# A change to a kernel

A Trainium2 kernel in Tile for eight cores. Each change is traced through the code before it is run; then its result is given, and at the end why.

## The inputs

From the reference program:

~~~python
D_MODEL = 1024
BATCH = 1
SEQ = 256
DEPTH = 2
N_MIXERS = 2
HEAD_DIM = 64
MIX_WIDTH = D_MODEL
MEM_HEADS = 4
MEM_WIDTH = MEM_HEADS * HEAD_DIM
TOK_WIDTH = MIX_WIDTH - MEM_WIDTH
MEM_LEN = 256
S5_GROUP_CH = 16
S5_GROUPS = TOK_WIDTH // S5_GROUP_CH
S5_STATE = 64
DT_MIN = 0.001
DT_MAX = 0.1
MOBA_HEADS = TOK_WIDTH // HEAD_DIM
MOBA_BLOCK = 256
MOBA_TOPK = 3
Q_CHUNK = 32
FFN_HIDDEN = -(-(8 * D_MODEL) // (3 * 256)) * 256
N_S5_LAYERS = (DEPTH + 1) // 2
N_MOBA_LAYERS = DEPTH // 2
RMS_EPS = 1e-6
NEG_INF = -1e30
kernel_name = "hybrid_s5_moba_memory_trunk"
~~~

The reference program's inputs, by name, type and shape, before any split over the cores:

~~~text
x: bfloat16 [1, 256, 1024]
mem: bfloat16 [1, 256, 1024]
mem_norm_g: bfloat16 [1024]
w_mem_kv: bfloat16 [1024, 512]
mix_norm_g: bfloat16 [2, 1024]
s5_w_in: bfloat16 [1, 1024, 1024]
s5_lambda_re: bfloat16 [1, 48, 64]
s5_lambda_im: bfloat16 [1, 48, 64]
s5_log_dt: bfloat16 [1, 48]
s5_b_re: bfloat16 [1, 48, 64, 16]
s5_b_im: bfloat16 [1, 48, 64, 16]
s5_c_re: bfloat16 [1, 48, 16, 64]
s5_c_im: bfloat16 [1, 48, 16, 64]
s5_d: bfloat16 [1, 768]
s5_w_glu: bfloat16 [1, 768, 768]
s5_b_glu: bfloat16 [1, 768]
moba_w_in: bfloat16 [1, 1024, 2560]
w_out: bfloat16 [2, 1024, 1024]
ffn_norm_g: bfloat16 [2, 1024]
w_gate: bfloat16 [2, 1024, 2816]
w_up: bfloat16 [2, 1024, 2816]
w_down: bfloat16 [2, 2816, 1024]
final_norm_g: bfloat16 [1024]
~~~

## The kernel

This version passes the check below. Parts that the changes do not touch are left out, as marked.

~~~python
import numpy as np
import concourse.bass as bass
import concourse.tile as tile
from concourse import mybir
from concourse.masks import make_identity
BF = mybir.dt.bfloat16
F16 = mybir.dt.float16
F32 = mybir.dt.float32
ALU = mybir.AluOpType
ACTF = mybir.ActivationFunctionType
AX = mybir.AxisListType
ET = mybir.EngineType
ALL = ("core_a", "core_b", "hbm")
GROUPS = [list(range(8))]
EPS = 1e-6
MAGIC = 12582912.0
TWO_PI = 6.283185307179586
HT = ((0, 128), (128, 128), (256, 96))
def input_shard_spec():
    return {
        "mem": (None, ALL, None),
        "s5_lambda_re": (None, ALL, None),
        "s5_lambda_im": (None, ALL, None),
        "s5_log_dt": (None, ALL),
        "s5_b_re": (None, ALL, None, None),
        "s5_b_im": (None, ALL, None, None),
        "s5_c_re": (None, ALL, None, None),
        "s5_c_im": (None, ALL, None, None),
        "s5_d": (None, ALL),
        "s5_w_glu": (None, None, ALL),
        "s5_b_glu": (None, ALL),
        "w_out": (None, None, ALL),
        "ffn_norm_g": (None, ALL),
        "w_gate": (None, None, ALL),
        "w_up": (None, None, ALL),
        "w_down": (None, ALL, None),
    }
def _core_table():
    slopes = 2.0 ** (-8.0 * (np.arange(12) + 1) / 12)
    t = np.zeros((8, 202), np.float32)
    for c in range(8):
        h0 = c + c // 2
        t[c, 0:2] = slopes[h0:h0 + 2]
        t[c, 2 + c] = 1.0
        na = 64 if c % 2 == 0 else 32
        t[c, 10:10 + na] = 1.0
        t[c, 106 + na:202] = 1.0
    return t
def _lane_table():
    p = np.arange(128)
    tok = 4 * (p % 32) + p // 32
    t = np.zeros((128, 320 + 256), np.float32)
    for q in range(4):
        t[p, 64 * q + 4 * (4 * (p % 4) + (p % 16) // 4) + q] = 1.0
    t[:, 256:320] = (p[:, None] // 4) == (p[None, :64] // 4)
    d = tok[:, None] - tok[None, :]
    t[:, 320:448] = 128 + d
    t[:, 448:576] = np.where(d >= 0, d, 1e30)
    return t
def kernel(tc, ins, outs):
    nc = tc.nc
    V, A, P, T, S = nc.vector, nc.scalar, nc.gpsimd, nc.tensor, nc.sync
# ... lines 63 to 67 left out
    def after(dma, ins_):
        if ins_ is not None:
            tc.add_manual_dep(dma.ins, ins_.ins.name, mybir.DependencyInfo(mybir.DependencyClass.Sync, mybir.DependencyReason.DATA), reason="load pacing")
        return dma
# ... lines 72 to 76 left out
    ):
        def sb(shape, dt, name):
            return sp.tile(shape, dt, name=name)
        def rot(shape, dt, tag, bufs=2):
            return rp.tile(shape, dt, name=tag, tag=tag, bufs=bufs)
        def ps_mm(shape, name, dt=F32):
            return pp.tile(shape, dt, name=name, tag="mm", bufs=4)
        def ps_tp(shape, name, dt=BF):
            return pp.tile(shape, dt, name=name, tag="tp", bufs=2)
        warm = sb([128, 1], F32, "warm")
        V.memset(warm[:], 0.0)
        A.activation(warm[:], warm[:], ACTF.Exp)
        jk = pp.tile([128, 512], F32, name="jk", tag="jk", bufs=1)
        fill = wp.tile([128, 512], BF, name="fill")
        V.memset(fill[:], 0.0)
        def busy(n):
            for _ in range(n):
                T.matmul(jk[:], fill[:, 0:128], fill[:], start=True, stop=True)
        def ps_sm(shape, name, dt=F32):
            return pp.tile(shape, dt, name=name, tag="sm", bufs=1)
        def kcols(w, start, n):
            return w.rearrange("(k p) n -> p k n", p=128)[:, :, bass.ds(start, n)]
# ... lines 99 to 105 left out
        bc = sb([128, 2, 3, 16], BF, "bc")
        cc = sb([96, 2, 2, 64], BF, "cc")
        d_t = sb([32, 3], BF, "d_t")
        bglu = sb([96, 1], BF, "bglu")
        gfr = sb([4, 256], BF, "gfr")
        win = wp.tile([128, 8, 160], BF, name="win")
        wkv = wp.tile([128, 8, 96], BF, name="wkv")
        wglu = wp.tile([96, 8, 96], BF, name="wglu")
        wo = [wp.tile([128, 8, 128], BF, name=f"wo{l}") for l in range(2)]
        wgu = [wp.tile([128, 8, 2, 352], BF, name=f"wgu{l}") for l in range(2)]
        wd = [wp.tile([128, 3, 1024], BF, name=f"wd{l}") for l in range(2)]
        ctab = wp.tile([128, 202], F32, name="ctab")
        lane = wp.tile([128, 576], F32, name="lane")
        wmo = wp.tile([128, 8, 416], BF, name="wmo")
        gfin = wp.tile([64, 256], F32, name="gfin")
# ... lines 121 to 123 left out
        A.dma_start(out=ldt[:], in_=ins["s5_log_dt"][0].rearrange("(a b) -> b a", b=2))
        A.dma_start(out=prow[0:3, :], in_=ins["s5_lambda_re"][0].rearrange("(a b) p -> a (b p)", b=2))
        A.dma_start(out=prow[3:6, :], in_=ins["s5_lambda_im"][0].rearrange("(a b) p -> a (b p)", b=2))
        A.dma_start(out=xm[32:64, :], in_=mem)
        S.dma_start(out=win[:, :, 0:96], in_=kcols(ins["s5_w_in"][0], pid * 96, 96))
        for ri, sfx in enumerate(("re", "im")):
            S.dma_start(out=bc[:, ri], in_=ins["s5_b_" + sfx][0].rearrange("(a b) p c -> (b p) a c", b=2))
        for ri, sfx in enumerate(("re", "im")):
            S.dma_start(out=cc[:, ri, 0, :], in_=ins["s5_c_" + sfx][0].rearrange("g c p -> (g c) p"))
        S.dma_start(out=ctab[:], in_=core_tab[bass.ds(pid, 1), :].to_broadcast([128, 202]))
        tail = []
        def paced(dep, out_, in_):
            d = S.dma_start(out=out_, in_=in_)
            after(d, dep)
            if len(tail) >= 6:
                after(d, tail[-6])
            tail.append(d)
        def load_mem(dep):
            paced(dep, win[:, :, 96:160], kcols(ins["s5_w_in"][0], (pid // 2) * 64 + 768, 64))
            paced(dep, wkv[:, :, 0:64], kcols(ins["w_mem_kv"], (pid // 2) * 64, 64))
            paced(dep, wkv[:, :, 64:96], kcols(ins["w_mem_kv"], pid * 32 + 256, 32))
            paced(dep, bglu[:], ins["s5_b_glu"].rearrange("o n -> n o"))
            paced(dep, wglu[:], ins["s5_w_glu"][0].rearrange("(k p) n -> p k n", p=96))
            for h in range(2):
                paced(dep, xo[:, h, :], x[128 * h:128 * h + 128, bass.ds(pid * 128, 128)].rearrange("(c j) n -> j c n", j=4))
        def load_wo(dep, l):
            paced(dep, wo[l][0:96, 0:4], ins["w_out"][l, 0:384].rearrange("(k p) n -> p k n", p=96))
            paced(dep, wo[l][0:96, 4:8], ins["w_out"][l, 384:768].rearrange("(k p) n -> p k n", p=96))
            paced(dep, wo[l][96:128], ins["w_out"][l, 768:1024].rearrange("(k p) n -> p k n", p=32))
        def load_gu(dep, l, i):
            for q in range(4):
                paced(dep, wgu[l][:, 2 * q:2 * q + 2, i, :], ins[("w_gate", "w_up")[i]][l].rearrange("(k p) n -> p k n", p=128)[:, 2 * q:2 * q + 2, :])
        def load_wd(dep, l):
            for j in range(2):
                paced(dep, wd[l][:, j, :], ins["w_down"][l, 128 * j:128 * j + 128, :])
            paced(dep, wd[l][0:96, 2, :], ins["w_down"][l, 256:352, :])
        def load_tabs(dep):
            paced(dep, lane[:], lane_tab[:, :])
            paced(dep, gfr[:], ins["final_norm_g"].rearrange("(q n) -> q n", q=4))
        mw = ins["moba_w_in"][0]
        def load_mo(dep):
            for o, n, st in ((0, 128, (pid + pid // 2) * 64), (128, 128, (pid + pid // 2) * 64 + 768),
                             (256, 96, pid * 96 + 1536), (352, 64, (pid // 2) * 64 + 2304)):
                for q in range(2):
                    paced(dep, wmo[:, 4 * q:4 * q + 4, o:o + n], kcols(mw, st, n)[:, 4 * q:4 * q + 4, :])
        ident = wp.tile([128, 128], BF, name="ident")
        make_identity(nc, ident[:])
        ntab = wp.tile([128, 73], F32, name="ntab")
# ... lines 172 to 174 left out
        P.dma_start(out=grow2[:], in_=ins["mem_norm_g"].rearrange("(k p) -> k p", p=128))
        P.dma_start(out=grow3[:], in_=ins["ffn_norm_g"][:, :])
        P.dma_start(out=d_t[:], in_=ins["s5_d"][0].rearrange("(a q) -> q a", a=3))
        gm = wp.tile([128, 2], F32, name="gm")
# ... lines 179 to 181 left out
        ones1 = wp.tile([128, 1], BF, name="ones1")
        V.memset(ones1[:], 1.0)
        mhalf = wp.tile([128, 2], F32, name="mhalf")
# ... lines 185 to 192 left out
        sel2 = wp.tile([2, 128], BF, name="sel2")
        V.tensor_copy(sel2[:].rearrange("p (b q) -> p b q", b=2), ident[0:2, 0:2].unsqueeze(2).to_broadcast([2, 2, 64]))
        sel4 = wp.tile([4, 64], BF, name="sel4")
        V.tensor_copy(sel4[:].rearrange("p (b q) -> p b q", q=4), ident[0:4, 0:4].unsqueeze(1).to_broadcast([4, 16, 4]))
        identh = wp.tile([128, 128], F16, name="identh")
        V.tensor_copy(identh[:], ident[:])
        permh = wp.tile([128, 128], F16, name="permh")
        V.tensor_copy(permh[:].rearrange("p (s j c) -> p j s c", s=8, j=4), ident[:].rearrange("p (j s c) -> p j s c", s=8, j=4))
        nident = wp.tile([128, 128], F16, name="nident")
        V.tensor_scalar_mul(nident[:], ident[:], -1.0)
        identf = wp.tile([128, 128], F32, name="identf")
        V.tensor_copy(identf[:], ident[:])
        rep32 = wp.tile([32, 4, 32], BF, name="rep32")
        V.tensor_copy(rep32[:], ident[0:32, 0:32].unsqueeze(1).to_broadcast([32, 4, 32]))
        ones64 = wp.tile([64, 128], F32, name="ones64")
        V.memset(ones64[:], 1.0)
        halfpi = wp.tile([128, 1], F32, name="halfpi")
        V.memset(halfpi[:], TWO_PI / 4)
        ag_r = sb([128, 8, 64], F32, "ag_r")
        ag_h = [sb([128, 8, 256], F16, f"ag_h{i}") for i in range(2)]
        ag_y = [sb([96, 8, 128], F16, f"ag_y{h}") for h in range(2)]
        ag_m = [[sb([128, 8, 128], F16, f"ag_m{l}{h}") for h in range(2)] for l in range(2)]
        ag_x = [[sb([128, 8, 128], F16, f"ag_x{l}{h}") for h in range(2)] for l in range(3)]
        ag_s = [[sb([128, 8, 1], F32, f"ag_s{l}{h}") for h in range(2)] for l in range(3)]
        rs_0 = [sb([128, 8, 128], F16, f"rs_0{h}") for h in range(2)]
        rs_1 = [sb([128, 1024], F16, f"rs_1{h}") for h in range(2)]
        ag_o = [sb([64, 8, 256], BF, f"ag_o{h}") for h in range(2)]
        recvs = ag_h + [ag_r] + ag_y + ag_m[0] + ag_m[1] + ag_x[0] + ag_x[1] + ag_x[2] + ag_s[0] + ag_s[1] + ag_s[2] + rs_0 + rs_1 + ag_o
        with (
            tc.collective(replica_groups=GROUPS, shared_outs=[t[:] for t in recvs], sems=len(recvs)) as cc_,
            tc.manual_schedule(engines={ET.PE, ET.Activation, ET.DVE, ET.Pool}),
        ):
            sem_of = {id(t): s for t, s in zip(recvs, cc_.sems)}
            def gather(dst, src):
                s = sem_of[id(dst)]
                inc = cc_.remote_dma_broadcast_einops(dst[:], src, remote_sem=s, repeat="R p f -> S p R f")
                cc_.wait_inc(s, inc, acquire=[dst[:]])
            def alltoall(dst, src, pat, **kw):
                s = sem_of[id(dst)]
                inc = cc_.remote_dma_broadcast_einops(dst[:], src, remote_sem=s, rearrange=pat, **kw)
                cc_.wait_inc(s, inc, acquire=[dst[:]])
            def rstd_from(ss, r):
                t = rot([128, 1], F32, "rstd_t", 4)
                V.tensor_scalar(t[:], ss, 1.0 / 1024, EPS, ALU.mult, ALU.add)
                P.tensor_tensor(r, t[:], mhalf[:, 0:1], op=ALU.pow)
            rT = ps_sm([128, 6], "rT", BF)
            dps = ps_mm([128, 3], "dps")
            T.matmul(dps[:], sel2[:], ldt[:], start=True, stop=True)
            T.transpose(rT[:], prow[:], ident[0:6, 0:6])
            dt = sb([128, 3], F32, "dt")
            A.activation(dt[:], dps[:], ACTF.Exp)
            lam = sb([128, 2, 3], F32, "lam")
            V.tensor_copy(lam[:].rearrange("p a b -> p (a b)"), rT[:])
            ld = sb([128, 2, 3], F32, "ld")
            V.tensor_tensor(ld[:], lam[:], dt[:].unsqueeze(1).to_broadcast([128, 2, 3]), op=ALU.mult)
            mag = sb([128, 3, 9], F32, "mag")
            V.tensor_tensor(mag[:], ld[:, 0, :].unsqueeze(2).to_broadcast([128, 3, 9]),
                            ntab[:, 0:9].unsqueeze(1).to_broadcast([128, 3, 9]), op=ALU.mult)
            A.activation(mag[:].rearrange("p a b -> p (a b)"), mag[:].rearrange("p a b -> p (a b)"), ACTF.Exp)
            ssx = sb([64, 2], F32, "ssx")
            junk = sb([64, 1024], BF, "junk")
            A.activation(junk[:, 0:512], xm[:, 0:512], ACTF.Square, accum_out=ssx[:, 0:1])
            thf = sb([128, 3], F32, "thf")
            V.tensor_scalar_mul(thf[:], ld[:, 1, :], 1.0 / TWO_PI)
            fl = lambda t: t.rearrange("p a b -> p (a b)")
            f2 = lambda t: t.rearrange("p a b c -> p (a b c)")
            def phase_steps(n0, n, nm):
                ph = sb([128, 2, 3, n], F32, nm)
                phr = sb([128, 3, n], F32, nm + "_r")
                return ph, [
                    lambda: V.tensor_tensor(ph[:, 1], thf[:].unsqueeze(2).to_broadcast([128, 3, n]),
                                            ntab[:, n0:n0 + n].unsqueeze(1).to_broadcast([128, 3, n]), op=ALU.mult),
                    lambda: V.tensor_scalar(fl(phr[:]), fl(ph[:, 1]), MAGIC, MAGIC, ALU.add, ALU.subtract),
                    lambda: V.tensor_tensor(fl(ph[:, 1]), fl(ph[:, 1]), fl(phr[:]), op=ALU.subtract),
                    lambda: V.scalar_tensor_tensor(fl(ph[:, 0]), fl(ph[:, 1]), -1.0, fl(ph[:, 1]), ALU.mult, ALU.max),
                ]
            def cos_sin(dst, ph):
                A.activation(fl(dst[:, 0]), fl(ph[:, 0]), ACTF.Sin, scale=-TWO_PI, bias=halfpi[:])
                A.activation(fl(dst[:, 1]), fl(ph[:, 1]), ACTF.Sin, scale=TWO_PI)
            gT = ps_mm([128, 16], "gT", BF)
            T.transpose(gT[:], grow[:], ident[0:16, 0:16])
            gx = sb([128, 27], F32, "gx")
            xT = [sb([128, 8, 32], F16, f"xT{i}") for i in range(2)]
            tpx = [ps_tp([128, 8, 32], f"tpx{i}") for i in range(2)]
            for i in range(2):
                for k in range(8):
                    T.transpose(tpx[i][:, k, :], xm[32 * i:32 * i + 32, 128 * k:128 * k + 128], ident[32 * i:32 * i + 32, 32 * i:32 * i + 32])
            gT2 = ps_mm([128, 8], "gT2", BF)
            T.transpose(gT2[:], grow2[:], ident[0:8, 0:8])
            V.tensor_copy(gx[:, 0:16], gT[:])
            V.tensor_tensor(xT[0][:], tpx[0][:], gx[:, 0:8].unsqueeze(2).to_broadcast([128, 8, 32]), op=ALU.mult)
            gather(ag_h[0], xT[0][:].rearrange("p k c -> p (k c)"))
            ph, ph_steps = phase_steps(0, 9, "ph")
            phb, phb_steps = phase_steps(9, 64, "phb")
            rxm = sb([64, 1], F32, "rxm")
            V.tensor_tensor_reduce(junk[:, 512:1024], xm[:, 512:1024], xm[:, 512:1024], 1.0, 0.0, ALU.mult, ALU.add, ssx[:, 1:2])
            V.tensor_scalar(rxm[:], ssx[:, 0:1], ssx[:, 1:2], 1024 * EPS, ALU.add, ALU.add)
            P.tensor_tensor(rxm[:], rxm[:], mhalf[0:64, 0:1], op=ALU.pow)
            for st in ph_steps:
                st()
            V.tensor_copy(gx[:, 16:24], gT2[:])
            tr = sb([128, 2, 3, 9], F32, "tr")
            cos_sin(tr, ph)
            phb_steps[0]()
            dr = sb([64, 64], F32, "dr")
            V.tensor_scalar(dr[:], identf[0:64, 0:64], rxm[:], 32.0, ALU.mult, ALU.mult)
            V.tensor_tensor(xT[1][:], tpx[1][:], gx[:, 16:24].unsqueeze(2).to_broadcast([128, 8, 32]), op=ALU.mult)
            rps = ps_mm([128, 64], "rps")
            T.matmul(rps[:], ones64[:], dr[:], start=True, stop=True)
            rrow = sb([128, 64], F32, "rrow")
            dx = V.tensor_copy(rrow[:], rps[:])
            gather(ag_r, rrow[:])
            gather(ag_h[1], xT[1][:].rearrange("p k c -> p (k c)"))
            load_mem(dx)
            load_wo(dx, 0)
            load_tabs(dx)
            load_gu(dx, 0, 0)
            load_gu(dx, 0, 1)
            load_wd(dx, 0)
            phb_steps[1]()
            phb_steps[2]()
            bd = sb([128, 2, 3, 32], BF, "bd")
            P.tensor_tensor(bd[:].rearrange("p r a (g c) -> p (r a) g c", g=2),
                            bc[:].rearrange("p r a c -> p (r a) c").unsqueeze(2).to_broadcast([128, 6, 2, 16]),
                            gm[:].unsqueeze(1).unsqueeze(3).to_broadcast([128, 6, 2, 16]), op=ALU.mult)
            den = sb([128, 2, 3], F32, "den")
            P.tensor_tensor(den[:], lam[:], lam[:], op=ALU.mult)
            dsum = sb([128, 3], F32, "dsum")
            P.tensor_tensor(dsum[:], den[:, 0], den[:, 1], op=ALU.add)
            pw = sb([128, 2, 3, 9], F32, "pw")
            ek = sb([128, 3, 3, 64], F32, "ek")
            phb_steps[3]()
            cos_sin(ek, phb)
            A.activation(fl(ek[:, 2]), fl(phb[:, 1]), ACTF.Sin, scale=-TWO_PI)
            gelu_warm = sb([128, 1], F32, "gelu_warm")
            A.activation(gelu_warm[:], ek[:, 2, 2, 63:64], ACTF.Gelu)
            V.tensor_tensor(pw[:], tr[:], mag[:].unsqueeze(1).to_broadcast([128, 2, 3, 9]), op=ALU.mult)
            V.reciprocal(dsum[:], dsum[:])
            w1p = {}
            pairs = {"ir": (1, 0), "rr": (0, 0), "ii": (1, 1), "ri": (0, 1)}
            def make_w1p(key):
                ar, br = pairs[key]
                w1p[key] = sb([128, 3, 4, 32], F16, "w1p_" + key)
                V.tensor_tensor(
                    w1p[key][:], pw[:, ar, :, 0:4].unsqueeze(3).to_broadcast([128, 3, 4, 32]),
                    bd[:, br].unsqueeze(2).to_broadcast([128, 3, 4, 32]), op=ALU.mult)
            V.tensor_copy(cc[:, :, 1, :], cc[:, :, 0, :])
            cps = ps_mm([128, 2, 96], "cps", BF)
            for ri in range(2):
                T.transpose(cps[:, ri], cc[:, ri].rearrange("p d q -> p (d q)"), ident[0:96, 0:96])
            dcol_ps = ps_sm([128, 3], "dcol_ps")
            T.matmul(dcol_ps[:], rep32[:].rearrange("p a b -> p (a b)"), d_t[:], start=True, stop=True)
            busy(3)
            gT3 = ps_mm([128, 2], "gT3", BF)
            T.transpose(gT3[:], grow3[:], ident[0:2, 0:2])
            make_w1p("rr")
            make_w1p("ii")
            cd = sb([128, 2, 3, 32], BF, "cd")
            V.tensor_tensor(cd[:].rearrange("p r a (g c) -> p (r a) g c", g=2),
                            cps[:].rearrange("p r (a g c) -> p (r a) g c", g=2, a=3),
                            gm[:].unsqueeze(1).unsqueeze(3).to_broadcast([128, 6, 2, 16]), op=ALU.mult)
            make_w1p("ri")
            make_w1p("ir")
            lp = sb([128, 2, 3], F32, "lp")
            nm = sb([128, 2, 3], F32, "nm")
            P.tensor_scalar_add(nm[:, 0], pw[:, 0, :, 5], -1.0)
            P.tensor_copy(nm[:, 1], pw[:, 1, :, 5])
            P.tensor_tensor(lp[:], lam[:], dsum[:].unsqueeze(1).to_broadcast([128, 2, 3]), op=ALU.mult)
            fp = sb([128, 2, 3], F32, "fp")
            fq = sb([128, 2, 3], F32, "fq")
            P.tensor_tensor(fp[:], nm[:], lp[:, 0:1].to_broadcast([128, 2, 3]), op=ALU.mult)
            P.tensor_tensor(fq[:], nm[:], lp[:, 1:2].to_broadcast([128, 2, 3]), op=ALU.mult)
            ff = sb([128, 2, 3], F32, "ff")
            P.tensor_tensor(ff[:, 0], fp[:, 0], fq[:, 1], op=ALU.add)
            P.tensor_tensor(ff[:, 1], fp[:, 1], fq[:, 0], op=ALU.subtract)
            V.tensor_copy(gx[:, 24:26], gT3[:])
            qa = sb([128, 2, 3, 5], F32, "qa")
            qb = sb([128, 2, 3, 5], F32, "qb")
            qn = sb([128, 2, 3, 5], F32, "qn")
            P.tensor_tensor(qa[:], pw[:, :, :, 4:9], ff[:, 0].unsqueeze(1).unsqueeze(3).to_broadcast([128, 2, 3, 5]), op=ALU.mult)
            P.tensor_tensor(qb[:], pw[:, :, :, 4:9], ff[:, 1].unsqueeze(1).unsqueeze(3).to_broadcast([128, 2, 3, 5]), op=ALU.mult)
            P.tensor_tensor(qn[:, 0], qa[:, 0], qb[:, 1], op=ALU.subtract)
            P.tensor_tensor(qn[:, 1], qa[:, 1], qb[:, 0], op=ALU.add)
            qneg = sb([128, 2, 3, 5], F32, "qneg")
            P.tensor_scalar_mul(qneg[:], qn[:], -1.0)
            w1 = [sb([128, 3, 128], F16, f"w1_{ri}") for ri in range(2)]
            def make_w1(ri):
                a, b, idn = (("rr", "ii", nident), ("ri", "ir", identh))[ri]
                wps = ps_mm([128, 3, 128], f"w1ps{ri}")
                for q in range(3):
                    T.matmul(wps[:, q], w1p[a][:, q].rearrange("p j c -> p (j c)"), identh[:], start=True, stop=False)
                    T.matmul(wps[:, q], w1p[b][:, q].rearrange("p j c -> p (j c)"), idn[:], start=False, stop=True)
                A.copy(w1[ri][:].rearrange("p a n -> p (a n)"), wps[:].rearrange("p a n -> p (a n)"))
            make_w1(0)
            make_w1(1)
            def hx(i, k, a, b):
                return ag_h[i][:, a:b, 32 * k:32 * k + 32]
            U = sb([128, 3, 2, 32], F16, "U")
            ups = ps_mm([128, 3, 2, 32], "ups")
            for q in range(3):
                for k in range(8):
                    rhs4 = ag_h[0][:, :, 32 * k:32 * k + 32].rearrange("p (h j) c -> p h j c", h=2)
                    for j in range(4):
                        T.matmul(ups[32 * j:32 * j + 32, q], win[:, k, 32 * q:32 * q + 32], rhs4[:, :, j, :],
                                 start=(k == 0), stop=(k == 7), tile_position=(0, 32 * j))
            rj = sb([128, 2, 32], F32, "rj")
            for j in range(4):
                (P if j % 2 else V).tensor_copy(rj[32 * j:32 * j + 32], ag_r[32 * j:32 * j + 32, :, 0:32].rearrange("p (h j) c -> p j h c", j=4)[:, j])
            V.tensor_tensor(U[:], ups[:], rj[:].unsqueeze(1).to_broadcast([128, 3, 2, 32]), op=ALU.mult)
            dcol = sb([128, 3], F32, "dcol")
            A.copy(dcol[:], dcol_ps[:])
            dtoe = sb([128, 3, 128], BF, "dtoe")
            for q in range(3):
                A.mul(dtoe[:, q], ident[:], dcol[:, q:q + 1])
            cw = {}
            def make_cw(key, eng):
                qr, cr = {"ii": (1, 1), "rr": (0, 0), "ri": (0, 1), "ir": (1, 0)}[key]
                cw[key] = sb([128, 3, 5, 32], F16, "cw_" + key)
                eng.tensor_tensor(cw[key][:], (qn if qr == cr else qneg)[:, qr].unsqueeze(3).to_broadcast([128, 3, 5, 32]),
                                  cd[:, cr].unsqueeze(2).to_broadcast([128, 3, 5, 32]), op=ALU.mult)
            make_cw("ii", P)
            make_cw("rr", V)
            make_cw("ir", V)
            make_cw("ri", P)
            def make_cfa(ri):
                a, b, idn = (("rr", "ii", nident), ("ri", "ir", identh))[ri]
                cfp = ps_tp([128, 3, 160], f"cfp{ri}", F32)
                for q in range(3):
                    T.matmul(cfp[:, q], identh[:], cw[a][:, q].rearrange("p a c -> p (a c)"), start=True, stop=False)
                    T.matmul(cfp[:, q], idn[:], cw[b][:, q].rearrange("p a c -> p (a c)"), start=False, stop=True)
                A.copy(cfa[ri][:, :, 3:8, :], cfp[:].rearrange("p q (a c) -> p q a c", a=5))
            m4 = sb([128, 2, 3, 32], F32, "m4")
            for ri in range(2):
                P.tensor_copy(m4[:, ri], mag[:, :, 8:9].to_broadcast([128, 3, 32]))
            P.memset(m4[:, :, :, 0:1], 0.0)
            ec = ek[:, 0].unsqueeze(1).to_broadcast([128, 2, 3, 64])
            es = ek[:, 1:3]
            t1 = sb([128, 2, 2, 3, 32], F32, "t1")
            t2 = sb([128, 2, 2, 3, 32], F32, "t2")
            w = sb([128, 2, 2, 3, 32], F32, "w")
            v = [ps_mm([128, 2, 3, 64], f"v{sw}") for sw in range(2)]
            for sw in range(2):
                for ri in range(2):
                    for q in range(3):
                        T.matmul(v[sw][:, ri, q], w1[ri ^ sw][:, q], U[:, q].rearrange("p h c -> p (h c)"), start=True, stop=True)
            def recur(h):
                ks = slice(32 * h, 32 * h + 32)
                f1 = lambda t: t[:, h].rearrange("p r a k -> p (r a k)")
                V.tensor_tensor(t1[:, h], v[0][:, :, :, ks], ec[:, :, :, ks], op=ALU.mult)
                V.tensor_tensor(t2[:, h], v[1][:, :, :, ks], es[:, :, :, ks], op=ALU.mult)
                V.tensor_tensor(f1(t1), f1(t1), f1(t2), op=ALU.add)
                if h == 1:
                    V.tensor_tensor(t1[:, 1, :, :, 0:1], t1[:, 1, :, :, 0:1], carry[:], op=ALU.add)
                V.tensor_tensor_scan(f1(w), m4[:].rearrange("p r a k -> p (r a k)"), f1(t1), 0.0, ALU.mult, ALU.add)
                V.tensor_tensor(p1[:, :, :, 1 + 32 * h:33 + 32 * h], w[:, h], ec[:, :, :, ks], op=ALU.mult)
                V.tensor_tensor(p2[:, :, :, 1 + 32 * h:33 + 32 * h], w[:, h], es[:, :, :, ks], op=ALU.mult)
            recur(0)
            carry = sb([128, 2, 3, 1], F32, "carry")
            V.tensor_tensor(carry[:], w[:, 0, :, :, 31:32], mag[:, :, 8:9].unsqueeze(1).to_broadcast([128, 2, 3, 1]), op=ALU.mult)
            qm_ps = ps_mm([64, 256], "qm_ps")
            for k in range(8):
                T.matmul(qm_ps[:], win[:, k, 96:160], hx(0, k, 0, 8), start=(k == 0), stop=(k == 7))
            make_cfa(0)
            make_cfa(1)
            toe = sb([128, 3, 128], F16, "toe")
            tps = ps_tp([128, 3, 128], "tps", F32)
            for q in range(3):
                for ri in range(2):
                    for j in range(4):
                        T.matmul(tps[32 * j:32 * j + 32, q], bd[:, ri, q, :],
                                 cfa[ri][:, q, 3 - j:7 - j, :].rearrange("p a c -> p (a c)"),
                                 start=(ri == 0), stop=(ri == 1), tile_position=(0, 32 * j))
            A.copy(toe[:].rearrange("p a n -> p (a n)"), tps[:].rearrange("p a n -> p (a n)"))
            y_own = [sb([96, 128], F16, f"y_own{h}") for h in range(2)]
            yh = [sb([96, 128], F16, f"yh{h}") for h in range(2)]
            def emit_y(h):
                ks = slice(32 * h, 32 * h + 32)
                y = ps_mm([128, 128], f"y{h}")
                steps = [dtoe, (0, p1, 0), (1, p1, 1), (1, p2, 0), (0, p2, 1), toe]
                for i in range(4):
                    for si, st in enumerate(steps):
                        for q in range(3):
                            o = y[32 * q:32 * q + 32, 32 * i:32 * i + 32]
                            if st is dtoe or st is toe:
                                T.matmul(o, st[:, q, 32 * i:32 * i + 32], U[:, q, h, :],
                                         start=(si == 0), stop=(si == 5), tile_position=(0, 32 * q))
                            else:
                                wi, src, part = st
                                T.matmul(o, cfa[wi][:, q, 4 + i, :], src[:, part, q, ks],
                                         start=False, stop=False, tile_position=(0, 32 * q))
                A.activation(y_own[h][:], y[0:96, :], ACTF.Gelu)
                gather(ag_y[h], y_own[h][:])
            emit_y(0)
            recur(1)
            qm0 = sb([64, 256], F32, "qm0")
            V.scalar_tensor_tensor(qm0[:].rearrange("p (r c) -> p r c", r=8), qm_ps[:].rearrange("p (r c) -> p r c", r=8), 0.125, ag_r[0:64, :, 0:32], ALU.mult, ALU.mult)
            kvp = ps_mm([96, 256], "kvp")
            for k in range(8):
                T.matmul(kvp[:], wkv[:, k, :], hx(1, k, 0, 8), start=(k == 0), stop=(k == 7))
            emit_y(1)
            km = sb([64, 256], F32, "km")
            V.tensor_tensor(km[:].rearrange("p (r c) -> p r c", r=8), kvp[0:64, :].rearrange("p (r c) -> p r c", r=8), ag_r[0:64, :, 32:64], op=ALU.mult)
            vT = sb([96, 256], F16, "vT")
            V.tensor_tensor(vT[64:96, :].rearrange("p (r c) -> p r c", r=8), kvp[64:96, :].rearrange("p (r c) -> p r c", r=8), ag_r[64:96, :, 32:64], op=ALU.mult)
            bh = sb([96, 1], F32, "bh")
            V.tensor_scalar_mul(bh[:], bglu[:], 0.5)
            def mem_scores(qm, tag):
                s = ps_mm([128, 256], "ms_" + tag)
                for i in range(2):
                    T.matmul(s[:, 128 * i:128 * i + 128], qm, km[:, 128 * i:128 * i + 128], start=True, stop=True)
                return s
# ... lines 504 to 509 left out
            exp_warm = sb([96, 1], F32, "exp_warm")
            A.activation(exp_warm[:], y_own[1][:, 0:1], ACTF.Exp, scale=0.0)
            place = sb([128, 8, 128], BF, "place")
            P.tensor_tensor(place[:], ident[:].unsqueeze(1).to_broadcast([128, 8, 128]), ctab[:, 2:10].unsqueeze(2).to_broadcast([128, 8, 128]), op=ALU.mult)
            def flip(pr, nk, tag, ev):
                n = nk // 128
                tp = ps_tp([128, 2, 128], "tp_" + tag, F16)
                for k in range(n):
                    T.transpose(tp[:, k, :], pr[:, 128 * k:128 * k + 128], identh[:])
                pT = rot([128, 2, 128], F16, "pT_" + tag)
                (A.copy if ev is A else ev.tensor_copy)(pT[:, 0:n].rearrange("p a q -> p (a q)"), tp[:, 0:n].rearrange("p a q -> p (a q)"))
                return pT
            def row_max(s):
                nmax = rot([128, 1], F32, "mmax")
                V.reduce_max(nmax[:], s[:], axis=AX.X, negate=True)
                return nmax
# ... lines 526 to 528 left out
            for h in range(2):
                prm0.append(rot([128, 256], F16, "pr_m"))
                rs0.append(rot([128, 1], F32, "rs_m"))
                A.activation(prm0[h][:], ms0[h][:], ACTF.Exp, bias=nmax0[h][:], accum_out=rs0[h][:])
            for h in range(2):
                z = ps_mm([96, 128], f"z{h}")
                for k in range(8):
                    d = T.matmul(z[:], wglu[:, k, :], ag_y[h][:, k, :], start=(k == 0), stop=(k == 7))
# ... lines 537 to 540 left out
                th = rot([96, 128], F32, "th")
                A.activation(th[:], z[:], ACTF.Tanh, bias=bh[:], scale=0.5)
                pT = flip(prm, 256, "m", V)
                mo = ps_mm([128, 128], f"mo{h}")
                for k in range(2):
                    T.matmul(mo[96:128, :], vm[:, k, :], pT[:, k, :], start=(k == 0), stop=(k == 1), tile_position=(0, 96))
                d = V.scalar_tensor_tensor(mix[0][h][0:96, :], th[:], 1.0, yh[h][:], ALU.add, ALU.mult)
                A.copy(mix[0][h][96:128, :], mo[96:128, :])
                gather(ag_m[0][h], mix[0][h][:])
            busy(1)
            j8 = sb([128, 8], F32, "j8")
            V.tensor_tensor_reduce(j8[:], gx[:, 8:16], ctab[:, 2:10], 1.0, 0.0, ALU.mult, ALU.add, gx[:, 26:27])
            alibi = []
            for a in range(2):
# ... lines 555 to 560 left out
            def out_proj(l, h, terms):
                acc = ps_mm([128, 128], f"x1_{l}{h}")
                for i, (lhs, rhs) in enumerate(terms):
                    T.matmul(acc[:], lhs, rhs, start=(i == 0), stop=False)
                for k in range(8):
                    T.matmul(acc[:], wo[l][:, k, :], ag_m[l][h][:, k, :], start=False, stop=(k == 7))
                return acc
            def share_a(acc, g, dst):
                snd = rot([128, 128], F16, "snd", 4)
                A.mul(snd[:], acc[:], g)
                gather(dst, snd[:])
            def share_b(acc, l, h):
                sq = rot([128, 128], BF, "sq")
                A.activation(sq[:], acc[:], ACTF.Square)
                if l == 2:
                    A.copy(hi[l][h][:].rearrange("p (s j c) -> p j s c", s=8, j=4), acc[:].rearrange("p (j s c) -> p j s c", s=8, j=4))
                else:
                    A.copy(hi[l][h][:], acc[:])
                ssp = ps_sm([128, 1], f"ssp{l}{h}")
                busy(3)
                T.matmul(ssp[:], sq[:], ones1[:], start=True, stop=True)
                ssc = rot([128, 1], F32, "ssc", 4)
                V.tensor_copy(ssc[:], ssp[:])
                gather(ag_s[l][h], ssc[:])
            def share_x(acc, g, dst, l, h):
                share_a(acc, g, dst)
                share_b(acc, l, h)
            def xk(src, k):
                return src[:, k, :]
            def norm_of(src):
                ss = rot([128, 1], F32, "ss", 3)
                V.tensor_reduce(ss[:], src[:].rearrange("p r o -> p (r o)"), axis=AX.X, op=ALU.add)
                r = rot([128, 1], F32, "rcol", 3)
                rstd_from(ss[:], r[:])
                return r
            first = {}
            def gate_mm(l, h, src):
                gt = ps_mm([128, 352], f"gt{l}{h}")
                for k in range(8):
                    d = T.matmul(gt[:], xk(src, k), wgu[l][:, k, 0, :], start=(k == 0), stop=(k == 7))
                    if k == 0:
                        first[f"gt{l}{h}"] = d
                return gt
            def gate_up(l, h, src, ssrc, gt=None):
                gt = gate_mm(l, h, src) if gt is None else gt
                ups_ = []
                for o, n in ((0, 256), (256, 96)):
                    up = ps_mm([128, 256], f"up{l}{h}{o}")
                    for k in range(8):
                        T.matmul(up[:, 0:n], xk(src, k), wgu[l][:, k, 1, o:o + n], start=(k == 0), stop=(k == 7))
                    ups_.append(up)
                def fin():
# ... lines 613 to 616 left out
                    th = rot([128, 352], F32, "thg")
                    A.activation(th[:], gt[:], ACTF.Tanh, scale=r2[:, 0:1])
                    ga = rot([128, 352], F32, "ga")
                    hid = rot([128, 352], F16, "hid")
                    V.scalar_tensor_tensor(ga[:], th[:], 1.0, gt[:], ALU.add, ALU.mult)
                    for up, o, n in ((ups_[0], 0, 256), (ups_[1], 256, 96)):
                        V.scalar_tensor_tensor(hid[:, o:o + n], up[:, 0:n], r2[:, 1:2], ga[:, o:o + n], ALU.mult, ALU.mult)
                    return hid
                return fin
            def hid_T(hid, perm):
                hT = rot([128, 3, 128], F16, "hT")
                tp = ps_tp([128, 2, 128], "tp_hid", F32)
                for j in range(2):
                    T.matmul(tp[:, j, :], hid[:, 128 * j:128 * j + 128], perm[:], start=True, stop=True)
                A.copy(hT[:, 0:2].rearrange("p a q -> p (a q)"), tp[:].rearrange("p a q -> p (a q)"))
                tp2 = ps_tp([96, 128], "tp_hid2", F32)
                T.matmul(tp2[:], hid[:, 256:352], perm[:], start=True, stop=True)
                V.tensor_copy(hT[0:96, 2], tp2[:])
                busy(2)
                return hT
            def down(l, h, hT, extra=None):
                part = rot([128, 1024], F16, "part")
                for c in range(4):
                    dn = ps_mm([128, 256], f"do{l}{h}{c}")
                    for j, (o, n) in enumerate(HT):
                        first[f"do{l}{h}"] = T.matmul(dn[:], hT[0:n, j], wd[l][0:n, j, 256 * c:256 * c + 256], start=(j == 0), stop=(j == 2 and extra is None))
                    if extra is not None:
                        T.matmul(dn[:], extra, place[:, 2 * c:2 * c + 2].rearrange("p a q -> p (a q)"), start=False, stop=True)
# ... lines 645 to 651 left out
            def send_0(h, hid):
                part, _ = down(0, h, hid_T(hid, identh))
                alltoall(rs_0[h], part[:].rearrange("p (r f) -> p r f", r=8), "R p S f -> S p R f")
            def sum_0(h):
                acc = ps_mm([128, 128], f"x2_{h}")
                busy(2)
                T.matmul(acc[:], identh[:], hi[0][h][:], start=True, stop=False)
                for k in range(8):
                    T.matmul(acc[:], rs_0[h][:, k, :], identh[:], start=False, stop=(k == 7))
                return acc
            def share_2(h, acc):
                share_x(acc, gx[:, 26:27], ag_x[1][h], 1, h)
# ... lines 664 to 680 left out
            va = [sb([128, 2, 96], F16, f"va{h}") for h in range(2)]
            def att_proj(h, mid=None, mid2=None):
                src = ag_x[1][h]
                pj = ps_mm([128, 416], f"pj{h}")
# ... lines 685 to 710 left out
            def att_scores(h, qmT):
                busy(1)
                s_ = [ps_mm([128, 256], f"s{h}{a}") for a in range(2)]
                for i in range(h + 1):
                    for a in range(2):
                        first[f"s{h}"] = T.matmul(s_[a][:, 128 * i:128 * i + 128], qkT[h][64 * a:64 * a + 64, 0], qkT[i][64 * a:64 * a + 64, 1], start=True, stop=True)
                return s_, mem_scores(qmT[:], f"l1{h}")
            def att_soft(h, s_, sm, mid=None):
                nk = 128 * (h + 1)
                den = rot([128, 3], F32, "den3")
# ... lines 721 to 762 left out
            def share_1(h):
                share_x(out_proj(1, h, [(identh[:], hi[1][h][:])]), gx[:, 25:26], ag_x[2][h], 2, h)
# ... lines 765 to 780 left out
            def last_a(h, hid):
                part, _ = down(1, h, hid_T(hid, permh), hi[2][h][:])
                alltoall(rs_1[h], part[:], "R (S a) f -> S (R a) f", sizes={"a": 16})
# ... lines 784 to 814 left out
~~~

## The check

Each version is built for the chip and then run in the instruction-level simulator with its race detector on. The run must end, and the outputs must be finite and agree with the reference within bounds. A version can fail by a data race, a semaphore race, a deadlock, NaN or inf, wrong values, a read of memory that it has not written, or a refusal by the build. The simulator fills memory that was never written with NaN and refuses most reads of bytes that still belong to an earlier tile. Tile gives a tile its slot at its first write; tiles of one tag take their slots in the order in which the code first writes them, while other ready work may be reordered; a deadlock over slots is found when the kernel is built.

## Change 1, to the kernel above

~~~diff
--- before.py
+++ after.py
@@ -256,15 +256,16 @@
             V.tensor_scalar_mul(thf[:], ld[:, 1, :], 1.0 / TWO_PI)
             fl = lambda t: t.rearrange("p a b -> p (a b)")
             f2 = lambda t: t.rearrange("p a b c -> p (a b c)")
-            def phase_steps(n0, n, nm):
+            def phase_steps(n0, n, nm, eng):
                 ph = sb([128, 2, 3, n], F32, nm)
                 phr = sb([128, 3, n], F32, nm + "_r")
                 return ph, [
-                    lambda: V.tensor_tensor(ph[:, 1], thf[:].unsqueeze(2).to_broadcast([128, 3, n]),
+                    lambda: eng.tensor_tensor(ph[:, 1], thf[:].unsqueeze(2).to_broadcast([128, 3, n]),
                                             ntab[:, n0:n0 + n].unsqueeze(1).to_broadcast([128, 3, n]), op=ALU.mult),
-                    lambda: V.tensor_scalar(fl(phr[:]), fl(ph[:, 1]), MAGIC, MAGIC, ALU.add, ALU.subtract),
-                    lambda: V.tensor_tensor(fl(ph[:, 1]), fl(ph[:, 1]), fl(phr[:]), op=ALU.subtract),
-                    lambda: V.scalar_tensor_tensor(fl(ph[:, 0]), fl(ph[:, 1]), -1.0, fl(ph[:, 1]), ALU.mult, ALU.max),
+                    lambda: eng.tensor_scalar(fl(phr[:]), fl(ph[:, 1]), MAGIC, MAGIC, ALU.add, ALU.subtract),
+                    lambda: eng.tensor_tensor(fl(ph[:, 1]), fl(ph[:, 1]), fl(phr[:]), op=ALU.subtract),
+                    (lambda: P.tensor_scalar(fl(ph[:, 0]), fl(ph[:, 1]), 0.0, None, ALU.abs_max)) if eng is P else
+                    (lambda: V.scalar_tensor_tensor(fl(ph[:, 0]), fl(ph[:, 1]), -1.0, fl(ph[:, 1]), ALU.mult, ALU.max)),
                 ]
             def cos_sin(dst, ph):
                 A.activation(fl(dst[:, 0]), fl(ph[:, 0]), ACTF.Sin, scale=-TWO_PI, bias=halfpi[:])
@@ -281,36 +282,34 @@
             T.transpose(gT2[:], grow2[:], ident[0:8, 0:8])
             V.tensor_copy(gx[:, 0:16], gT[:])
             V.tensor_tensor(xT[0][:], tpx[0][:], gx[:, 0:8].unsqueeze(2).to_broadcast([128, 8, 32]), op=ALU.mult)
+            ph, ph_steps = phase_steps(0, 9, "ph", V)
+            phb, phb_steps = phase_steps(9, 64, "phb", P)
+            phb_steps[0]()
+            phb_steps[1]()
             gather(ag_h[0], xT[0][:].rearrange("p k c -> p (k c)"))
-            ph, ph_steps = phase_steps(0, 9, "ph")
-            phb, phb_steps = phase_steps(9, 64, "phb")
+            phb_steps[2]()
+            phb_steps[3]()
             rxm = sb([64, 1], F32, "rxm")
+            ph_steps[0]()
             V.tensor_tensor_reduce(junk[:, 512:1024], xm[:, 512:1024], xm[:, 512:1024], 1.0, 0.0, ALU.mult, ALU.add, ssx[:, 1:2])
+            ph_steps[1]()
             V.tensor_scalar(rxm[:], ssx[:, 0:1], ssx[:, 1:2], 1024 * EPS, ALU.add, ALU.add)
+            ph_steps[2]()
             P.tensor_tensor(rxm[:], rxm[:], mhalf[0:64, 0:1], op=ALU.pow)
-            for st in ph_steps:
-                st()
+            ph_steps[3]()
             V.tensor_copy(gx[:, 16:24], gT2[:])
             tr = sb([128, 2, 3, 9], F32, "tr")
             cos_sin(tr, ph)
-            phb_steps[0]()
+            ek = sb([128, 3, 3, 64], F32, "ek")
+            cos_sin(ek, phb)
+            A.activation(fl(ek[:, 2]), fl(phb[:, 1]), ACTF.Sin, scale=-TWO_PI)
+            gelu_warm = sb([128, 1], F32, "gelu_warm")
+            A.activation(gelu_warm[:], ek[:, 2, 2, 63:64], ACTF.Gelu)
+            V.tensor_copy(cc[:, :, 1, :], cc[:, :, 0, :])
             dr = sb([64, 64], F32, "dr")
             V.tensor_scalar(dr[:], identf[0:64, 0:64], rxm[:], 32.0, ALU.mult, ALU.mult)
-            V.tensor_tensor(xT[1][:], tpx[1][:], gx[:, 16:24].unsqueeze(2).to_broadcast([128, 8, 32]), op=ALU.mult)
             rps = ps_mm([128, 64], "rps")
             T.matmul(rps[:], ones64[:], dr[:], start=True, stop=True)
-            rrow = sb([128, 64], F32, "rrow")
-            dx = V.tensor_copy(rrow[:], rps[:])
-            gather(ag_r, rrow[:])
-            gather(ag_h[1], xT[1][:].rearrange("p k c -> p (k c)"))
-            load_mem(dx)
-            load_wo(dx, 0)
-            load_tabs(dx)
-            load_gu(dx, 0, 0)
-            load_gu(dx, 0, 1)
-            load_wd(dx, 0)
-            phb_steps[1]()
-            phb_steps[2]()
             bd = sb([128, 2, 3, 32], BF, "bd")
             P.tensor_tensor(bd[:].rearrange("p r a (g c) -> p (r a) g c", g=2),
                             bc[:].rearrange("p r a c -> p (r a) c").unsqueeze(2).to_broadcast([128, 6, 2, 16]),
@@ -320,13 +319,16 @@
             dsum = sb([128, 3], F32, "dsum")
             P.tensor_tensor(dsum[:], den[:, 0], den[:, 1], op=ALU.add)
             pw = sb([128, 2, 3, 9], F32, "pw")
-            ek = sb([128, 3, 3, 64], F32, "ek")
-            phb_steps[3]()
-            cos_sin(ek, phb)
-            A.activation(fl(ek[:, 2]), fl(phb[:, 1]), ACTF.Sin, scale=-TWO_PI)
-            gelu_warm = sb([128, 1], F32, "gelu_warm")
-            A.activation(gelu_warm[:], ek[:, 2, 2, 63:64], ACTF.Gelu)
             V.tensor_tensor(pw[:], tr[:], mag[:].unsqueeze(1).to_broadcast([128, 2, 3, 9]), op=ALU.mult)
+            rrow = sb([128, 64], F32, "rrow")
+            dx = V.tensor_copy(rrow[:], rps[:])
+            gather(ag_r, rrow[:])
+            load_mem(dx)
+            load_wo(dx, 0)
+            load_tabs(dx)
+            load_gu(dx, 0, 0)
+            load_gu(dx, 0, 1)
+            load_wd(dx, 0)
             V.reciprocal(dsum[:], dsum[:])
             w1p = {}
             pairs = {"ir": (1, 0), "rr": (0, 0), "ii": (1, 1), "ri": (0, 1)}
@@ -336,15 +338,21 @@
                 V.tensor_tensor(
                     w1p[key][:], pw[:, ar, :, 0:4].unsqueeze(3).to_broadcast([128, 3, 4, 32]),
                     bd[:, br].unsqueeze(2).to_broadcast([128, 3, 4, 32]), op=ALU.mult)
-            V.tensor_copy(cc[:, :, 1, :], cc[:, :, 0, :])
             cps = ps_mm([128, 2, 96], "cps", BF)
             for ri in range(2):
                 T.transpose(cps[:, ri], cc[:, ri].rearrange("p d q -> p (d q)"), ident[0:96, 0:96])
             dcol_ps = ps_sm([128, 3], "dcol_ps")
             T.matmul(dcol_ps[:], rep32[:].rearrange("p a b -> p (a b)"), d_t[:], start=True, stop=True)
-            busy(3)
             gT3 = ps_mm([128, 2], "gT3", BF)
             T.transpose(gT3[:], grow3[:], ident[0:2, 0:2])
+            U = sb([128, 3, 2, 32], F16, "U")
+            ups = ps_mm([128, 3, 2, 32], "ups")
+            for q in range(3):
+                for k in range(8):
+                    rhs4 = ag_h[0][:, :, 32 * k:32 * k + 32].rearrange("p (h j) c -> p h j c", h=2)
+                    for j in range(4):
+                        T.matmul(ups[32 * j:32 * j + 32, q], win[:, k, 32 * q:32 * q + 32], rhs4[:, :, j, :],
+                                 start=(k == 0), stop=(k == 7), tile_position=(0, 32 * j))
             make_w1p("rr")
             make_w1p("ii")
             cd = sb([128, 2, 3, 32], BF, "cd")
@@ -353,6 +361,7 @@
                             gm[:].unsqueeze(1).unsqueeze(3).to_broadcast([128, 6, 2, 16]), op=ALU.mult)
             make_w1p("ri")
             make_w1p("ir")
+            V.tensor_tensor(xT[1][:], tpx[1][:], gx[:, 16:24].unsqueeze(2).to_broadcast([128, 8, 32]), op=ALU.mult)
             lp = sb([128, 2, 3], F32, "lp")
             nm = sb([128, 2, 3], F32, "nm")
             P.tensor_scalar_add(nm[:, 0], pw[:, 0, :, 5], -1.0)
@@ -375,6 +384,7 @@
             P.tensor_tensor(qn[:, 1], qa[:, 1], qb[:, 0], op=ALU.add)
             qneg = sb([128, 2, 3, 5], F32, "qneg")
             P.tensor_scalar_mul(qneg[:], qn[:], -1.0)
+            gather(ag_h[1], xT[1][:].rearrange("p k c -> p (k c)"))
             w1 = [sb([128, 3, 128], F16, f"w1_{ri}") for ri in range(2)]
             def make_w1(ri):
                 a, b, idn = (("rr", "ii", nident), ("ri", "ir", identh))[ri]
@@ -387,14 +397,6 @@
             make_w1(1)
             def hx(i, k, a, b):
                 return ag_h[i][:, a:b, 32 * k:32 * k + 32]
-            U = sb([128, 3, 2, 32], F16, "U")
-            ups = ps_mm([128, 3, 2, 32], "ups")
-            for q in range(3):
-                for k in range(8):
-                    rhs4 = ag_h[0][:, :, 32 * k:32 * k + 32].rearrange("p (h j) c -> p h j c", h=2)
-                    for j in range(4):
-                        T.matmul(ups[32 * j:32 * j + 32, q], win[:, k, 32 * q:32 * q + 32], rhs4[:, :, j, :],
-                                 start=(k == 0), stop=(k == 7), tile_position=(0, 32 * j))
             rj = sb([128, 2, 32], F32, "rj")
             for j in range(4):
                 (P if j % 2 else V).tensor_copy(rj[32 * j:32 * j + 32], ag_r[32 * j:32 * j + 32, :, 0:32].rearrange("p (h j) c -> p j h c", j=4)[:, j])
~~~

### Trace

1. The diff, in order.
 - `phase_steps` takes `eng`. Its first three steps run on that engine, and step 3 on Pool becomes `P.tensor_scalar(..., 0.0, None, ALU.abs_max)`. SBUF tiles `ph`, `ph_r`, `phb`, `phb_r`.
 - `phb` moves to Pool, with steps 0 and 1 before `gather(ag_h[0], ...)` and 2 and 3 after it. The `ph` steps are interleaved with the `rxm` lines on Vector.
 - `ek`, `cos_sin(ek, phb)`, the negated Sin, `gelu_warm` and the `cc` duplicate move up. `xT[1]`, `rrow`, two gathers and the loads leave this spot.
 - `rrow`, `gather(ag_r)` and the loads reappear after `pw`.
 - `busy(3)` goes; `U`, `ups` and 96 matmuls move up to after `gT3`. PSUM tag "mm".
 - `xT[1]` reappears after `make_w1p("ir")`, and `gather(ag_h[1])` after `qneg`.
 - The old `ups` block is deleted.

2. Are the Pool operands legal? `thf`, `ntab`, `ph` and `phr` come from `sb` or `wp`, so all are SBUF F32. The Trainium skill's PSUM page bars GpSimd from PSUM; none of the four phb steps names a PSUM tile. Views: `ph[:, 1]` is [128,3,64], and `fl` makes [128,192] on both sides. Partitions are 128 throughout. The kernel already runs broadcast `tensor_tensor` on Pool (`bd`, `qa`). The new forms there are the two-operation `tensor_scalar` and `abs_max`; no printed line shows a refusal and the Trainium skill does not say which ALU operations Pool's `tensor_scalar` takes. This remains a small residual risk.

3. Do the values hold? Step 1 adds 12582912 = 1.5·2^23 and subtracts it. In fp32 this rounds to the nearest integer provided the intermediate is fp32; a phase of 3.3 gives 3.0 and step 2 leaves 0.3. If an intermediate were wider, step 1 would return 3.3 and the phase would be 0. The skill's GPSIMD page says the ordinary elementwise path computes in fp32, which supports the rounding. `abs_max` with 0.0 gives max(|x|, 0) = |x|, as max(−x, x) did: −0.3 becomes 0.3. Cosine is then sin(π/2 − 2π·0.3), with the argument within [−π/2, π/2]. Same numbers.

4. Pool to Pool: could step 1 read partitions another core is still writing in step 0? Every operand starts at partition 0 and covers 128, so core k reads only its own 16 partitions; in addition, Tile tracks RAW dependences and generates the semaphores. Closed twice.

5. Writers before readers. `thf` is written on Vector in a line above `phase_steps`; `phb_steps[0]` follows. `ek[:, 2]` reads `phb[:, 1]`, finished by step 2 before `cos_sin`. `gelu_warm` reads `ek[:, 2, 2, 63:64]` after its Sin. `tr` reads `ph` after `ph_steps[3]`. The ph steps run 0, 1, 2, 3 in order, with `ssx[:, 1:2]` written by the reduce before `rxm` uses it. `pw` uses `tr` and `mag`, both already written. `xT[1]` uses `gx[:, 16:24]`, copied from `gT2` far above. `ek` is no longer created later, so no second tile hides the first. `dx` is bound before all six load calls. `U` and `ups` are created once, and `ups` is later read by `V.tensor_tensor(U[:], ups[:], ...)`.

6. `ups` earlier: does it read something not arrived? It reads `win[:, k, 0:96]`, loaded by the early S DMA, not the paced 96:160 part; q=0 uses columns 0:32, q=2 uses 64:96. It reads `ag_h[0]`, whose gather and `wait_inc(..., acquire=[dst[:]])` precede it in the code. The first trip q=0, k=0, j=0 writes partitions 0:32 of bytes 0 to 255; the last writes partitions 96:128 of bytes 512 to 767, all inside one 2 KiB bank. A `start` for q=1 clears the bits of that bank and quadrant, but q=0 finished at k=7, and the skill's PSUM page says the data stay. No open group is damaged.

7. "mm" slots with four buffers. First writes now run dps(1), gT(2), gT2(3), rps(4), cps(5), gT3(6), ups(7), w1ps0(8), w1ps1(9), v0(10), v1(11), qm_ps(12). With rotation: ups needs gT2 gone, which `gx[:, 16:24]` does; w1ps0 needs rps, freed by `rrow`; w1ps1 needs cps, freed by `cd`; v0 needs gT3, freed by `gx[:, 24:26]`; v1 needs ups, freed by the `U` product, which v1 needs anyway; qm_ps needs w1ps0, freed by `A.copy`. Could a releasing line wait on the matmul it releases? `cd` and the gT3 copy come after `ups` in code, but sit on Vector and need only PE work issued before `ups`. No cycle.

8. Other tags. "tp": tpx0, tpx1, then cfp0, cfp1. tpx1 is now freed by the later `xT[1]`, still well before `make_cfa(1)`, and it needs nothing from cfp. "sm": rT is freed by `lam`, then dcol_ps by `A.copy(dcol...)`; between them there is no other "sm" tile. `jk` is written only by `busy`; dropping three matmuls removes no producer, since no printed line reads it.

9. Does the manual engine order deadlock? PE stops at `ups` until all eight cores have sent `ag_h[0]`. That send needs `xT[0]`: Vector and PE transposes, all ahead of `ups`. If the gather issues from Pool, it stands behind phb steps 0 and 1, which need only `thf` and `ntab`. The `ag_r` send needs `rrow`, from `rps`, on PE before `ups`. The `ag_h[1]` send needs `xT[1]` and, if Pool issues it, the chain up to `qneg`: `nm` from `pw`, `lp` from `dsum` after the reciprocal, `ff`. None of these needs PE work after gT3. So no core withholds a send while waiting for a later one. Even a blocking wait on Pool after each gather meets the sends in the same order on every core.

10. ACT and Vector neighbours. ACT runs tr's Sins, then ek's, which wait for Pool's phb step 3; Pool reaches that after the `ag_h[0]` gather, with no dependence on ACT's later work. Vector's `cc` duplicate now stands before `dr` and waits for the early `cc` DMAs; those are issued without `after`, so they do not depend on `dx`. If S were reordered to put a paced load first, `dx` would stand behind `cc`; the printed order puts `cc` before every paced load, and these loads are not ready until `dx`. This closes on readiness and order.

11. Semaphores and remote writes. Each receive tile has its own entry in `sem_of`, so moving `ag_h[1]` behind `ag_r` cannot let one increment satisfy the other's wait. Readers of `ag_h[1]` (`kvp`) and `ag_r` (`rj`) remain after their gathers. Each send source, `xT[0]`, `rrow`, `xT[1]`, has a private tile that is not rewritten later in the printed lines.

12. Weighing. No read, slot or wait is left uncovered. The riskiest new access is PE's early read of `ag_h[0]` in `ups`, covered by `cc_.wait_inc(s, inc, acquire=[dst[:]])` in the earlier gather, with a slot freed by `V.tensor_copy(gx[:, 16:24], gT2[:])`. The leftover doubt is whether the builder takes `abs_max` on Pool. The forecast is that the version passes.

Verdict before the run: it passes the check (chance of passing: 83 in 100).

### Result

The version was refused by the build.

~~~text
AssertionError: tensor_scalar on nc.gpsimd: op0=abs_max and op1=bypass must each be one of bypass, add, subtract, mult, max, min, is_equal, is_gt, is_ge, is_le, is_lt, the Pool engine's TENSOR_SCALAR op set (neuron-cc: NCC_IXCG966 "Instruction engine check failed (Pool)"; a bit-vector op pair is a Vector-engine-only form there, NCC_IBIR766). not_equal and the bit-vector ops run on nc.vector.tensor_scalar; divide, pow, mod and abs_max on neither engine's tensor_scalar
~~~

## Trying a fix

The message refuses `abs_max` as op0 of a `tensor_scalar` on Pool; bypass, its op1, is in the allowed set. The line is the change's new step 3 in `phase_steps`, taken because `phb` is made with `eng` = `P`. Step 2 of the trace left this only as a doubt. Step 1's `add` and `subtract` are in the set, and that call is built before `phb_steps[3]()`. A repair must give |x| from listed operations. 2·max(x, 0) − x does: for x = 0.3 it is 0.6 − 0.3, for −0.3 it is 0 + 0.3, and doubling is exact in fp32. Going back to Vector would undo the move; two Pool instructions keep it, and the second is a `subtract` `tensor_tensor`, as in `qn`. No other printed `tensor_scalar` on Pool uses `abs_max`.

~~~diff
--- before.py
+++ after.py
@@ -265,5 +265,6 @@
                     lambda: eng.tensor_scalar(fl(phr[:]), fl(ph[:, 1]), MAGIC, MAGIC, ALU.add, ALU.subtract),
                     lambda: eng.tensor_tensor(fl(ph[:, 1]), fl(ph[:, 1]), fl(phr[:]), op=ALU.subtract),
-                    (lambda: P.tensor_scalar(fl(ph[:, 0]), fl(ph[:, 1]), 0.0, None, ALU.abs_max)) if eng is P else
+                    (lambda: (P.tensor_scalar(fl(ph[:, 0]), fl(ph[:, 1]), 0.0, 2.0, ALU.max, ALU.mult),
+                              P.tensor_tensor(fl(ph[:, 0]), fl(ph[:, 0]), fl(ph[:, 1]), op=ALU.subtract))) if eng is P else
                     (lambda: V.scalar_tensor_tensor(fl(ph[:, 0]), fl(ph[:, 1]), -1.0, fl(ph[:, 1]), ALU.mult, ALU.max)),
                 ]
~~~

`max` and `mult` are both named in the allowed set, and the in-place `subtract` reads and writes the same elements, all from partition 0, so no Q7 core reads another's output. Both instructions run before `cos_sin(ek, phb)`, and no tile or byte is added. The remaining risk is a fault that the refusal hid in the moved `ups`, gathers or slots; steps 6 to 11 of the trace find none, so a pass is likely. Chance of passing: 85 in 100.

The patched version passed the check.

The run confirms that the build accepts `max` then `mult` on Pool and that the values hold; the patched version was not run on a chip. The patch cures the fault and keeps all four phb steps on Pool, for one more Pool instruction. "A repair must give |x| from listed operations" is too strict: `V.scalar_tensor_tensor` is accepted for `ph`, and using it for phb would take back one step, not "undo the move".

## Why change 1 failed

The rule that decides comes from the message: the build checks both operations of a `tensor_scalar` against the engine's own set, whatever the operands and the arithmetic. By the same message this absolute-value operation has no place in Vector's `tensor_scalar` either, so the choice of Pool was not the only obstacle. Before the change the line was protected by its form: both phases used Vector's `scalar_tensor_tensor` with `ALU.mult, ALU.max`.

On a chip. The build refuses this version, so no program exists and nothing reaches a chip.

The trace in hindsight. Step 2 went wrong. It saw that `abs_max` was a new form on Pool, called this a "small residual risk" and went on; step 12 repeated the doubt and still forecast a pass at 83. What was assumed is that Pool takes a form as long as no printed line shows it refused.

The printed code gave a warning. Pool uses `ALU.pow` through `P.tensor_tensor`, its scalar forms are `P.tensor_scalar_add` and `P.tensor_scalar_mul`, and `abs_max` appears nowhere in the printed kernel. A special lambda for one engine was the line to weigh most, and step 3 settled only its arithmetic.

The moves that steps 6 to 11 traced stay in the patched version, which passed, so the run showed no second fault behind the refusal.

To carry over. When a change moves elementwise work to Pool, check each op0 and op1 of its `tensor_scalar` against the set that the build accepts there; `abs_max` is in neither engine's set, and an operation's use in `tensor_tensor` on the same engine does not show that `tensor_scalar` takes it.
